# A change to a kernel

A Trainium2 kernel in Tile. Each change is traced through the code before it is run; then its result is given, and at the end why.

## The reference

~~~python
import jax, jax.numpy as jnp
from jax import lax
import numpy as np
D_MODEL = 1024
BATCH = 1
SEQ = 2048
DEPTH = 1
CHUNK = 64
POOL_WIDTH = D_MODEL // 2
POOL_GROUPS = 4
POOL_GROUP_DIM = POOL_WIDTH // POOL_GROUPS
POOL_WINDOWS = (2, 4, 8, 16)
CONV_WIDTH = D_MODEL // 2
CONV_K = 31
D_FF = 4 * D_MODEL
IN_COLS = POOL_WIDTH + 2 * CONV_WIDTH + 2 * D_MODEL
EPS = 1e-6
kernel_name = "hybrid_pool_conformer_conv_gated_block"
def rmsnorm(x, g):
    xf = x.astype(jnp.float32)
    y = xf * lax.rsqrt(jnp.mean(xf * xf, axis=-1, keepdims=True) + EPS)
    return (y * g.astype(jnp.float32)).astype(x.dtype)
def layernorm(x, g, b):
    xf = x.astype(jnp.float32)
    mu = jnp.mean(xf, axis=-1, keepdims=True)
    var = jnp.mean(jnp.square(xf - mu), axis=-1, keepdims=True)
    y = (xf - mu) * lax.rsqrt(var + EPS)
    return (y * g.astype(jnp.float32) + b.astype(jnp.float32)).astype(x.dtype)
def trailing_mean_minus_self(u, window):
    uf = u.astype(jnp.float32)
    c = jnp.cumsum(uf, axis=1)
    c_prev = jnp.pad(c, ((0, 0), (window, 0), (0, 0)))[:, : u.shape[1], :]
    count = jnp.minimum(jnp.arange(1, u.shape[1] + 1, dtype=jnp.float32), float(window))
    mean = (c - c_prev) / count[None, :, None]
    return (mean - uf).astype(u.dtype)
def pool_mixer(u, pool_w, pool_scale, w_pool_out):
    groups = jnp.split(u, POOL_GROUPS, axis=-1)
    pooled = jnp.stack([trailing_mean_minus_self(g, w) for g, w in zip(groups, POOL_WINDOWS)], axis=2)
    mixed = jnp.einsum('bsgc,gcd->bsgd', pooled, pool_w)
    mixed = mixed.reshape(u.shape) * pool_scale
    return mixed @ w_pool_out
def conformer_conv(glu_in, conv_w, conv_b, ln_g, ln_b, w_conv_out):
    a, gate = jnp.split(glu_in, 2, axis=-1)
    v = a * jax.nn.sigmoid(gate)
    rhs = conv_w.astype(v.dtype)[:, None, :]
    v = lax.conv_general_dilated(v, rhs, window_strides=(1,), padding=[(CONV_K - 1, 0)],
                                 dimension_numbers=('NWC', 'WIO', 'NWC'),
                                 feature_group_count=CONV_WIDTH) + conv_b
    v = layernorm(v, ln_g, ln_b)
    v = jax.nn.silu(v)
    return v @ w_conv_out
def setup_inputs(seed: int = 0) -> dict:
    key = jax.random.key(seed)
    ks = jax.random.split(key, 20)
    L, D = DEPTH, D_MODEL
    nrm = lambda k, shape, fan_in: jax.random.normal(k, shape, jnp.float32) * (fan_in ** -0.5)
    gain = lambda k, shape: 1.0 + 0.05 * jax.random.normal(k, shape, jnp.float32)
    return {
        "x": jax.random.normal(ks[0], (BATCH, SEQ, D), jnp.float32),
        "norm_mix_pre": gain(ks[1], (L, D)),
        "w_in": nrm(ks[2], (L, D, IN_COLS), D),
        "pool_w": nrm(ks[3], (L, POOL_GROUPS, POOL_GROUP_DIM, POOL_GROUP_DIM), POOL_GROUP_DIM),
        "pool_scale": gain(ks[4], (L, POOL_WIDTH)),
        "w_pool_out": nrm(ks[5], (L, POOL_WIDTH, D), POOL_WIDTH),
        "conv_w": nrm(ks[6], (L, CONV_K, CONV_WIDTH), CONV_K),
        "conv_b": 0.02 * jax.random.normal(ks[7], (L, CONV_WIDTH), jnp.float32),
        "conv_ln_g": gain(ks[8], (L, CONV_WIDTH)),
        "conv_ln_b": 0.02 * jax.random.normal(ks[9], (L, CONV_WIDTH), jnp.float32),
        "w_conv_out": nrm(ks[10], (L, CONV_WIDTH, D), CONV_WIDTH),
        "w_o": nrm(ks[11], (L, D, D), D),
        "norm_mix_post": gain(ks[12], (L, D)),
        "norm_mlp_pre": gain(ks[13], (L, D)),
        "w_up": nrm(ks[14], (L, D, D_FF), D),
        "w_down": nrm(ks[15], (L, D_FF, D), D_FF),
        "norm_mlp_post": gain(ks[16], (L, D)),
    }
def reference(x, norm_mix_pre, w_in, pool_w, pool_scale, w_pool_out, conv_w, conv_b,
              conv_ln_g, conv_ln_b, w_conv_out, w_o, norm_mix_post, norm_mlp_pre,
              w_up, w_down, norm_mlp_post):
    for l in range(DEPTH):
        h = rmsnorm(x, norm_mix_pre[l])
        proj = h @ w_in[l]
        u_pool, u_glu, g_a, g_b = jnp.split(
            proj, [POOL_WIDTH, POOL_WIDTH + 2 * CONV_WIDTH, POOL_WIDTH + 2 * CONV_WIDTH + D_MODEL], axis=-1)
        branch_a = pool_mixer(u_pool, pool_w[l], pool_scale[l], w_pool_out[l])
        branch_b = conformer_conv(u_glu, conv_w[l], conv_b[l], conv_ln_g[l], conv_ln_b[l], w_conv_out[l])
        merged = jax.nn.sigmoid(g_a) * branch_a + jax.nn.sigmoid(g_b) * branch_b
        x = x + rmsnorm(merged @ w_o[l], norm_mix_post[l])
        h = rmsnorm(x, norm_mlp_pre[l])
        f = jnp.square(jax.nn.relu(h @ w_up[l])) @ w_down[l]
        x = x + rmsnorm(f, norm_mlp_post[l])
    return x
_drawn_inputs = setup_inputs
def setup_inputs(seed=0):
    import zlib
    import numpy as np
    out = dict(_drawn_inputs(seed))
    spreads = {}
    factors = {'conv_b': 3.583, 'conv_ln_b': 6.818}
    for name, (base, spread) in spreads.items():
        noise = np.random.default_rng([zlib.crc32(name.encode()), seed]).standard_normal(out[name].shape)
        drawn = base * np.exp(spread * noise) if base else spread * noise
        out[name] = __import__('jax').numpy.asarray(drawn.astype(out[name].dtype))
    for name, factor in factors.items():
        out[name] = (out[name] * factor).astype(out[name].dtype)
    return out
~~~

## The kernel

This version passes the check below. Parts that the changes do not touch are left out, as marked.

~~~python
from contextlib import ExitStack, contextmanager, nullcontext
import concourse.bass as bass
import concourse.tile as tile
from concourse import mybir
from concourse._compat import with_exitstack
from concourse.masks import make_identity
F32 = mybir.dt.float32
F32R = mybir.dt.float32r
I32 = mybir.dt.int32
AF = mybir.ActivationFunctionType
ALU = mybir.AluOpType
NOSYNC = mybir.DependencyInfo(mybir.DependencyClass.NoSync, mybir.DependencyReason.SCHED_ONLY)
P = 128
D = 1024
SEQ = 2048
T = 512
TB = 1024
NB = SEQ // TB
DC = D // P
CPS = DC // 2
CW = 512
CC = CW // P
TAPS = 31
DFF = 4096
SLABS = DFF // D
# ... lines 26 to 33 left out
C_PSC = 8
# ... lines 35 to 42 left out
NCONST = C_CW + CC * TAPS
# ... lines 44 to 52 left out
def block_kernel(
# ... lines 54 to 57 left out
    w_pool: bass.AP,
    w_po: bass.AP,
# ... lines 60 to 65 left out
):
# ... lines 67 to 71 left out
    p_dram = pool("dram", 1, space=bass.MemoryType.DRAM)
# ... lines 73 to 80 left out
    def nm(s):
        seq[0] += 1
        return f"{s}_{seq[0]}"
    def mk(pl, tag, dt=F32, shape=(P, TB)):
        return pl.tile(list(shape), dt, tag=tag, name=nm(tag))
    def dram(tag, shape=(P, TB), dt=F32):
        return p_dram.tile(list(shape), dt, tag=nm(tag), name=nm(tag))
# ... lines 88 to 97 left out
    def load(o, src):
        return nc.sync.dma_start(o, src)
    def aside(o, src):
        return nc.gpsimd.dma_start(o, src)
# ... lines 102 to 107 left out
    def ordered(i):
        to = marks.get(mybir.EngineType.PE)
        if to is not None:
            tc.add_manual_dep(i.ins, to.name, NOSYNC, reason="main line")
# ... lines 112 to 128 left out
        last, at = traced[-1], dict(marks)
# ... lines 130 to 140 left out
    nc.gpsimd.memset(inv_d, 1.0 / D)
    inv_c = p_const.tile([P, 1], F32, tag="invc", name="inv_c")
    nc.gpsimd.memset(inv_c, 1.0 / CW)
    vd = [dram("vd", (P, TAPS - 1 + SEQ)) for _ in range(CC)]
    ud = [dram("ud", (P, HALO + SEQ)) for _ in range(CC)]
    def clear_halos():
        zero = mk(p_ws, "ws")[:, : TAPS - 1]
        nc.gpsimd.memset(zero, 0.0)
        for c in range(CC):
            aside(vd[c][:, : TAPS - 1], zero)
            aside(ud[c][:, :HALO], zero[:, :HALO])
    sad, sbd, mad, x1d = (
        {(b, c, t): dram(tag) for b in range(NB) for c in range(CPS) for t in (0, 1)}
        for tag in ("sad", "sbd", "mad", "x1d")
    )
    yd, zd, mxd = (
        {(b, c, p): dram(tag, dt=dt) for b in range(NB) for c in range(CC) for p in parts}
        for tag, dt, parts in (("yd", F32, (0,)), ("zd", F32, (0,)), ("mxd", F32, (0,)))
    )
    fd, lod = {}, {}
    def col(i):
        return cst[:, i : i + 1]
    def split(src, pl, tag):
        hi = mk(pl, tag, F32R)
        lo = mk(pl, tag, F32R)
        nc.scalar.copy(hi, src)
        sub(lo, src, f32(hi))
        return hi, lo
    def split_w(src, n=TB, low=None, home=None):
        hi = mk(*(home or (p_wh, "wh")), F32R)
        lo = mk(*(home or (p_wl, "wl")), F32R)
        nc.scalar.copy(hi[:, :n], src[:, :n])
# ... lines 173 to 178 left out
    def load_w(src, key):
        with tc.high_priority(offset=ahead[0]):
            raw = mk(p_wr, "wr")
            load(raw, src)
            known = kept.get((key, "low"))
            w = split_w(raw) if known is None else None
            if key is None:
                return w
        if w is None:
            with tc.high_priority(offset=260):
                w = split_w(raw, low=known)
        if known is None:
            kept[key, "low"] = dram("kept")
            later.append((kept[key, "low"], f32(w[1])))
        return w
# ... lines 194 to 203 left out
    def matmuls(ps, w, at, rhs, start=True, stop=True, main=True):
        order = passes(len(rhs))
        for n, (wp, k, xp) in enumerate(order):
            i = nc.tensor.matmul(
                ps,
                w[wp][:, (at + k) * P : (at + k + 1) * P],
                rhs[k][xp],
                start=start and n == 0,
                stop=stop and n == len(order) - 1,
                skip_group_check=True,
            )
            if main and n == 0:
                ordered(i)
        return i
    def psum(lab):
        return ps_mm.tile([P, TB], F32, tag="mm", name=nm(lab))
    def cell_rhs(cells):
        return [
            tuple(part[:, c * T : (c + 1) * T] for part in cell) for cell in cells for c in (0, 1)
        ]
    def product(ps, w, cells, start=True, stop=True):
# ... lines 225 to 227 left out
    def half_of(ps, q):
        return ps[q] if isinstance(ps, tuple) else ps[:, q * T : (q + 1) * T]
    def spans(ps):
        if isinstance(ps, tuple):
            return [(slice(q * T, (q + 1) * T), p) for q, p in enumerate(ps)]
        return [(slice(0, TB), ps)]
    def weight_parts(src, key, b, keep, raw):
        s = {}
        def get(q):
            if q not in raw:
                raw[q] = mk(p_wr, "wr")
                load(raw[q], src[q])
            return raw[q]
# ... lines 241 to 262 left out
        def save(i, what, tile):
            kept[key, i, what] = dram("kept")
            later.append((kept[key, i, what], f32(tile)))
# ... lines 266 to 286 left out
    def token_parts(ops, raw, pl, tag, tmp, order=(1, 2, 5, 6, 3, 7, 4)):
# ... lines 288 to 293 left out
        def both(i, cells):
            ops[i] = []
            for j in J:
                ops[i].append(split(cells(j), pl, tag))
# ... lines 298 to 317 left out
    class Parts:
# ... lines 319 to 323 left out
        def some(self, raw, n):
            self.raw = raw
            for _ in range(n):
# ... lines 327 to 331 left out
    class Octet:
# ... lines 333 to 339 left out
        def held(self, ps):
            s = tr()
            mark(nc.scalar.copy(s, ps))
# ... lines 343 to 345 left out
        def run(self, i, then, bg):
# ... lines 347 to 350 left out
            if i in (1, 2, 5):
                self.ps[acc] = psum(self.lab)
# ... lines 353 to 375 left out
    class Plain:
# ... lines 377 to 379 left out
        def get(self, q):
            self.raw[q] = mk(p_wr, "wr")
            load(self.raw[q], self.src[q])
# ... lines 383 to 385 left out
        def weight(self, m, t, k):
# ... lines 387 to 392 left out
            if not t:
                kept[self.key, (1, 2, "21", 4)[q], "low"] = o = dram("kept")
                aside(o, f32(w[1]))
# ... lines 396 to 398 left out
        def run(self, job, then, bg):
# ... lines 400 to 404 left out
            if k == 0:
                self.ps = psum(self.lab)
# ... lines 407 to 411 left out
            elif k:
                self.block[m] = tr()
                mark(nc.scalar.copy(self.block[m], self.ps))
# ... lines 415 to 440 left out
    def root_acc(st, ss, inv_n, at=0, start=None, stop=True):
# ... lines 442 to 497 left out
    def root_short(a, scale):
# ... lines 499 to 516 left out
        h = step(ALU.mult, h, -0.5 * 0.375**3 * scale, a, "s2")
        return step(ALU.add, h, 1.5 * 0.375 * scale, y, "sy")
# ... lines 519 to 542 left out
    def spread_pe(dg, w=None, order=False):
        rb = mk(ps_rb, "rb", F32, (P, T))
        if isinstance(dg, tuple):
# ... lines 546 to 573 left out
    class Squares:
        def __init__(self, tmp):
            self.tmp, self.ss = tmp, None
        def add(self, src, scale=1.0, own=False):
            sq = src if own else mk(*self.tmp)
            nc.scalar.activation(sq, src, AF.Square, scale=scale)
# ... lines 580 to 596 left out
    BIG, TR = (p_big, "big"), (p_tr, "tr")
    W = HALO + TB
    def tr(dt=F32):
        return mk(*TR, dt)
    nc.scalar.activation(small("s1", G), f32(ones)[:, :G], AF.Sigmoid)
    whole = tr()[:, :P]
# ... lines 603 to 606 left out
    ORDER_X = tuple((c, t) for t in (0, 1) for c in (0, 1, 2, 3))
    def gained(dst, src, gain, c):
        for i in (0, 1):
            s = slice(i * T, (i + 1) * T)
            nc.scalar.activation(dst[:, s], src[:, s], AF.Copy, scale=col(gain + 2 * c + i))
    def lazily(make):
        kept = {}
        def get(c, t):
            if (c, t) not in kept:
                kept[c, t] = make(c, t)
            return kept[c, t]
# ... lines 618 to 624 left out
    def first_half(o):
        with tc.high_priority(offset=URGENT):
# ... lines 627 to 630 left out
            load_x(0, x0, ORDER_X[2:CPS])
            for q in (1, 2, 3):
                o.get(q)
            load_x(0, x0, ORDER_X[CPS:])
    class FirstNorm:
        def __init__(self, t, r):
            self.t, self.r = t, r[:, t * T : (t + 1) * T]
        def squares(self):
            sq = Squares(TR)
            for c in range(CPS):
# ... lines 641 to 653 left out
        def spread(self):
            rb = spread_pe(self.dg, order=True)
            nc.scalar.copy(self.r, rb)
            r0[self.t] = rb if self.t == 0 else self.r
    def first_cell(c, t):
        x = x0[c, t]
        for i in (0, 1):
            s = slice(i * T, (i + 1) * T)
            nc.vector.scalar_tensor_tensor(
                x[:, s], x[:, s], col(C_PRE + 2 * c + i), r0[t], op0=ALU.mult, op1=ALU.mult
            )
        return x
    def first_parts(ops, cells):
        for k in (0, 1):
            ops["u", k] = []
            for j in (0, 1):
                c = 2 * k + j
                hi, lo = mk(*BIG, F32R), mk(*BIG, F32R)
                with tc.high_priority(offset=URGENT):
                    gained(hi, x0[c, 0], C_PRE, c)
                    for i in (0, 1):
                        s = slice(i * T, (i + 1) * T)
                        nc.vector.scalar_tensor_tensor(
                            lo[:, s], x0[c, 0][:, s], col(C_PRE + 2 * c + i), f32(hi)[:, s],
                            op0=ALU.mult, op1=ALU.subtract,
                        )
                ops["u", k].append((hi, lo))
                yield
        yield from token_parts(ops, cells, *BIG, TR, (1, 2, 8, 3, 5, 6, 7, 4))
    r_in = {}
    def in_stats(b):
        r = mk(p_ss, "r", F32, (P, W))[:, :TB]
        for t in (0, 1):
            sq = Squares(TR)
            for c in range(CPS):
                x = tr()
# ... lines 690 to 695 left out
            def got(_, rb):
                nc.scalar.copy(r[:, t * T : (t + 1) * T], rb)
            yield from inv_rms_steps([ss], inv_d, TR, 4, got)
        r_in[b] = r
    def input_parts(b, ops):
# ... lines 701 to 706 left out
        yield from token_parts(ops, lazily(make), *BIG, TR)
    def block_out(a, b):
        if b is None:
            return a
        o = tr()
        mark(add(o, a, b))
        return o
    def glu(b, parts):
        def one(u):
            sg = {}
            def sink(m, t, ps, s):
                g = block_out(ps, s)
                if m == 0:
                    sg[t] = g if s is not None else tr()
# ... lines 721 to 733 left out
    def pool_in(b, parts):
        def sink(m, t, ps, s):
            o = block_out(ps, s)
            if o is ps:
                o = tr()
                mark(nc.scalar.copy(o, ps))
# ... lines 740 to 743 left out
    def gate(b, parts, at, to, lab, keep):
        def one(u):
            def sink(m, t, ps, s):
                g = block_out(ps, s)
                o = tr() if g is ps else g
# ... lines 749 to 753 left out
    def conv_steps(b, groups, ahead=True):
        def get(c):
            v = window(TAPS - 1 + TB)
            load(v, vd[c][:, b * TB : b * TB + TAPS - 1 + TB])
            return v
        v = None
        for c in groups:
            if v is None:
                v = get(c)
                yield 1
            nv = None
            acc = mk(p_y, "y")
            for k in range(TAPS):
                wk = col(C_CW + c * TAPS + k)
                if k == 0:
                    nc.vector.tensor_scalar(
                        acc, v[:, :TB], wk, col(C_CB + c), op0=ALU.mult, op1=ALU.add
                    )
                else:
                    nc.vector.scalar_tensor_tensor(
                        acc, v[:, k : k + TB], wk, acc, op0=ALU.mult, op1=ALU.add
                    )
                if ahead and k == 15 and c != groups[-1]:
                    nv = get(c + 1)
                yield
            v = nv
            if c == 0:
                sums[b] = mk(p_ss, "sm")
                nc.vector.tensor_copy(sums[b], acc)
            else:
                add(sums[b], sums[b], acc)
            load(yd[b, c, 0], acc)
            yield
    def norm_steps(b, lag):
        yield 3 if b else 1
        sh, sl = split(sums[b], *TR)
        yield 3 if b else 1
        mu = mk(p_ss, "r", F32, (P, W))[:, :TB]
        y = {}
        def prefetch(c):
            y[c] = tr()
            load(y[c], yd[b, c, 0])
        for c in range(2):
            prefetch(c)
        for t in (0, 1):
            s = slice(t * T, (t + 1) * T)
            rb = mk(ps_rb, "rb", F32, (P, T))
            nc.tensor.matmul(rb, ones, sh[:, s], start=True, stop=False)
            nc.tensor.matmul(rb, ones, sl[:, s], start=False, stop=True)
            nc.scalar.activation(mu[:, s], rb, AF.Copy, scale=1.0 / CW)
        yield 1
        ss = mk(p_ss, "sm")
        for c in range(CC):
            if c + 2 < CC:
                prefetch(c + 2)
            sub(y[c], y[c], mu)
            load(yd[b, c, 0], y[c])
            sq = ss if c == 0 else tr()
            nc.scalar.activation(sq, y[c], AF.Square)
            if c % 2:
                yield 1
            if c:
                add(ss, ss, sq)
        yield lag
        r = mk(p_ss, "r", F32, (P, W))[:, :TB]
        halves = [ss[:, t * T : (t + 1) * T] for t in (0, 1)]
        def got(t, rb):
            nc.scalar.copy(r[:, t * T : (t + 1) * T], rb)
        yield from inv_rms_steps(halves, inv_c, TR, lag, got)
        prefetch(0)
        yield 1
        sg = {}
        for c in range(CC + 1):
            if c < CC:
                if c + 1 < CC:
                    prefetch(c + 1)
                mul(y[c], y[c], r)
                sg[c] = tr()
                nc.scalar.activation(
                    sg[c], y[c], AF.Sigmoid, scale=col(C_LG + c), bias=col(C_LB + c)
                )
                nc.scalar.activation(
                    y[c], y[c], AF.Identity, scale=col(C_LG + c), bias=col(C_LB + c)
                )
            if c:
                mul(y[c - 1], y[c - 1], sg[c - 1])
# ... lines 840 to 850 stand in the diff
            load(s, ud[g][:, b * TB : b * TB + W])
            load(u, ud[g][:, HALO + b * TB : HALO + b * TB + TB])
            return s, u
        s, u = get(0)
        yield 1
        for g in range(CC):
            w, m = WINDOWS[g], 1
            while m < w:
                lo = HALO - (w - 2 * m)
                s2 = window(W) if alone or m in (2, 8) else mk(p_ss, "r", F32, (P, W))
                add(s2[:, lo:], s[:, lo:], s[:, lo - m : W - m])
                s, m = s2, 2 * m
                yield
            if b == 0:
                mul(
                    s[:, HALO : HALO + w],
                    s[:, HALO : HALO + w],
                    cst[:, C_CNT + g * HALO : C_CNT + g * HALO + w],
                )
            nc.vector.scalar_tensor_tensor(
                u, s[:, HALO:], 1.0 / w, u, op0=ALU.mult, op1=ALU.subtract
            )
# ... lines 873 to 891 stand in the diff
        return hi, lo
    def parted(hi, lo):
        nc.scalar.copy(hi, f32(lo))
        sub(lo, f32(lo), f32(hi))
        return hi, lo
    def fetch(d, b):
        with tc.high_priority(offset=60):
            cells = [cell_of(d[b, c, 0], (BIG, BIG)) for c in range(CC)]
            return [parted(*c) for c in cells]
    def fetch_spread(d, b):
        homes = [BIG] * CC + [(p_ws, "ws")] * 2 + [TR] * 2
        cells = [cell_of(d[b, c, 0], (homes[c], homes[CC + c])) for c in range(CC)]
        return [parted(*c) for c in cells]
    def half(cells, t):
        return [tuple(p[:, t * T : (t + 1) * T] for p in hl) for hl in cells]
    def ahead_by_one(keys, fetch_one, n=1):
        coming = []
        for i, k in enumerate(keys):
            while len(coming) <= n and i + len(coming) < len(keys):
                coming.append(fetch_one(keys[i + len(coming)]))
            yield k, coming.pop(0)
    def branch_a(b, mixed, bg):
        def gate_of(k):
            sg = tr()
            with tc.high_priority(offset=150) if b else nullcontext():
                load(sg, sad[(b, *k)])
            return sg
# ... lines 919 to 925 stand in the diff
            mark(i)
            flush()
            with tc.high_priority(offset=URGENT):
                mark(mul(sg, ps, sg))
            load(mad[b, c, t], sg)
            bg()
    def merge(b, bg, made=none):
        z = fetch(zd, b)
        merged = {}
        def gate_of(k):
            sg, ma = tr(), tr()
            with tc.high_priority(offset=100) if b else nullcontext():
                load(sg, sbd[(b, *k)])
                load(ma, mad[(b, *k)])
            return sg, ma
        keys = [(c, t) for c in range(CPS) for t in (0, 1)]
        for (c, t), (sg, ma) in ahead_by_one(keys, gate_of, 1 + b):
            if t == 0:
                w = load_w(w_co[c], ("co", c))
            ps = psum("B")
            for q in (0, 1):
                i = matmuls(ps[:, q * T : (q + 1) * T], w, CC * q, half(z, t))
            mark(i)
            flush()
            mark(mul(sg, ps, sg))
            if b:
                merged[c, t] = mk(*BIG)
                add(merged[c, t], sg, ma)
                made(merged, {(1, 1): 2, (2, 0): 1, (2, 1): 1, (3, 0): 1}.get((c, t), 0))
            else:
                add(sg, sg, ma)
                merged[c, t] = split(sg, *BIG)
            bg()
        return merged
    q2, floors = {}, {}
    def out_proj(b, merged, halves, bg, made, early=none):
        o, x, rbs = {}, {}, {}
        chain = None
        def make(c, t):
            mul(two(o[c, t]), two(o[c, t]), per_token(rbs[t]))
            add(x[c, t], x[c, t], o[c, t])
            aside(x1d[b, c, t], x[c, t])
            gained(o[c, t], x[c, t], C_MPRE, c)
            return o[c, t]
        raw = lazily(make)
        for ts in halves:
            sq = {t: Squares(TR) for t in ts}
            for c in range(CPS):
                ws = [load_w(w_o[c % 2, 2 * (c // 2) + i], ("wo", c, i)) for i in (0, 1)]
                for t in ts:
                    ps = psum("wo")
                    for i in (0, 1):
                        for k in (0, 1):
                            i_mm = matmuls(
                                ps[:, i * T : (i + 1) * T], ws[k], 4 * i,
                                cell_rhs([merged[2 * k + j, t] for j in (0, 1)]),
                                start=k == 0, stop=k == 1,
                            )
                    mark(i_mm)
                    flush()
                    o[c, t] = mk(*BIG)
                    sq[t].add(ps)
                    gained(o[c, t], ps, C_POST, c)
                    bg()
                    if (c, t) == (1, 1):
                        early()
                    if chain is not None:
                        with behind():
                            if next(chain, 0) == 0 and c >= 2:
                                made(raw, 2)
            for t in ts:
                for c in range(CPS):
                    x[c, t] = mk(*BIG)
                    aside(x[c, t], xt[b, c, t])
# ... lines 1000 to 1012 left out
    WO = tuple((o, i) for i in ((1, 2),) for o in (0, 1) for i in (1, 2))
    WO += tuple((o, i) for i in (6, 7, 4, 5, 3) for o in (0, 1))
    def merged_parts(ops, cells):
        raw = lambda c, t: cells[c, t]
        t1, t2 = {}, {}
        def minus(a, b, home=TR):
# ... lines 1019 to 1021 left out
        def part(i, j, x):
            ops.setdefault(i, []).append(split(x, *BIG))
# ... lines 1024 to 1051 left out
        def get(q):
            t = mk(p_wr, "wr")
            load(t, src[q])
            return t
# ... lines 1056 to 1077 left out
    def out_proj_2(b, cells, made):
        o, x, rbs = {}, {}, {}
        sq = {t: Squares(TR) for t in (0, 1)}
        weight = [out_weights(u) for u in (0, 1)]
        ps, held = {}, {}
# ... lines 1083 to 1088 left out
        raw = lazily(make)
        def hold(key, p):
            held[key] = tr()
            mark(nc.scalar.copy(held[key], p))
# ... lines 1093 to 1100 left out
        def fetch_x(t):
            for c in range(CPS):
                x[c, t] = mk(*BIG)
                load(x[c, t], xt[b, c, t])
        def roots(t):
            def got(_, rb):
# ... lines 1107 to 1115 left out
        for n, (u, i) in enumerate(WO):
# ... lines 1117 to 1119 left out
            if i in (1, 2, 5):
                ps[k] = psum("wo")
# ... lines 1122 to 1142 left out
            with behind():
                for _ in range(STEPS.get((u, i), 0)):
# ... lines 1145 to 1148 left out
    def mlp_scale(b, buf):
        st = None
        for t in (0, 1):
            sq = Squares(buf)
            for c in range(0, CPS, 2):
                x = [mk(*buf) for _ in (0, 1)]
# ... lines 1155 to 1178 left out
    def mlp_up(b, parts):
        def one(u):
# ... lines 1181 to 1190 left out
            def sink(m, t, ps, s):
                o = tr()
# ... lines 1193 to 1198 left out
                def keep(i, cell, how=load):
                    fd[b, u, i] = dram("fd")
# ... lines 1201 to 1203 left out
                if b and (m, t) == (0, 0):
                    for k, d in other.items():
# ... lines 1206 to 1209 left out
                        keep(k, d, aside)
                if len(f) == 3 and (1, 0) not in f:
                    d = tr()
# ... lines 1213 to 1217 left out
                    if late:
                        e = f["e"] = tr()
                        add(e, d, f[0, 0])
                        keep("t2", e)
                if late and (m, t) == (1, 0):
                    h = tr()
# ... lines 1224 to 1228 left out
    def chain_of(*gens):
        for g in gens:
            yield from g
    class Lane:
        def __init__(self, rate, *gens):
            self.rate, self.gens, self.credit, self.wait = rate, list(gens), 0, 0
        def __call__(self):
            if self.wait:
                self.wait -= 1
                return
            self.credit += self.rate
            while self.credit >= 1 and self.gens:
                self.credit -= 1
                n = next(self.gens[0], 0)
                if n == 0:
                    self.gens.pop(0)
                    self.credit += 1
                elif n:
                    self.wait, self.credit = n - 1, 0
        def empty(self):
            with behind():
                for g in self.gens:
                    drain(g)
            self.gens = []
    lanes = []
    def bg():
        with behind():
            for lane in lanes:
                lane()
    def drain(gen):
        for _ in gen:
            pass
    def empty():
        for lane in lanes:
            lane.empty()
        lanes.clear()
    def run(*octets, **left):
        run_octets([o for group in octets for o in group], bg, **left)
    ahead[0] = 45
    cells0 = lazily(first_cell)
    parts = Parts(lambda ops: first_parts(ops, cells0))
    o1, o2 = glu(0, parts)
    first_half(o1)
    r = mk(p_ss, "r", F32, (P, W))[:, :TB]
    n0, n1 = (FirstNorm(t, r) for t in (0, 1))
    dve = InOrder(mybir.EngineType.DVE)
    def opening():
        act = InOrder(mybir.EngineType.Activation)
        idle(20, root_psum())
        with tc.high_priority(offset=URGENT):
            parts.step()
            o1.prepare(0, 0, 0)
            parts.need(("u", 0))
            parts.need(("u", 1))
            o1.prepare(0, 0, 1)
            n0.squares()
            o1.prepare(1, 0, 0)
            n1.squares()
        dve()
        o1.run((0, 0, 0), None, none)
        o1.run((0, 0, 1), None, none)
        with tc.high_priority(offset=URGENT):
            n0.sums()
            n0.root()
            o1.prepare(1, 0, 1)
            act()
            o2.prepare(1)
        dve()
        o1.run((1, 0, 0), None, none)
        with tc.high_priority(offset=URGENT):
            n0.spread()
            n1.sums()
            cells0(0, 0), cells0(1, 0)
            parts.need(1)
            n1.root()
        r0[0] = n0.r
        dve()
        o1.run((1, 0, 1), None, none)
        with tc.high_priority(offset=URGENT):
            cells0(2, 0), cells0(3, 0)
            parts.need(2)
            o2.prepare(2)
        dve()
        o2.run(1, None, none)
        with tc.high_priority(offset=URGENT):
            n1.spread()
            cells0(0, 1), cells0(1, 1)
            parts.need(8)
        dve()
        o2.run(2, None, none)
        dve.skip()
        with tc.high_priority(offset=URGENT):
            cells0(2, 1), cells0(3, 1)
            parts.need(3)
        dve()
    opening()
# ... lines 1325 to 1330 stand in the diff
            was(i, *a)
            if i == at:
                f()
        o.run = run
        return o
    def after_glu():
# ... lines 1337 to 1343 stand in the diff
    run_first(o1, then(lambda: lanes.append(stats), then(after_glu, o2, 6)), bg, dve)
    run(
        [then(more, pi)],
        gate(0, parts, 3, sad, "ga", "lows"),
        gate(0, parts, 5, sbd, "gb", "sums"),
# ... lines 1349 to 1354 stand in the diff
    lanes.clear()
    branch_a(0, mixed, parts.step)
    def marked(gen, k):
        yield from gen
        done.add(k)
    def behind_all(gen, *ks):
        while not done.issuperset(ks):
            yield 1
        yield from gen
    rest = [marked(chain_of(*rest), "conv")]
    lanes += [Lane(4, *rest, marked(norm_steps(0, 1), "norm"))]
    def parting():
        lanes[0].rate = 2.2
    def pooling():
        lanes[0].rate = 2.8
        lanes.append(Lane(1.7, pool_steps(1, False)))
        lanes.append(Lane(1.5, behind_all(conv_steps(1, (0, 1, 2, 3)), "conv", ("windows", 1))))
    pi = pool_in(1, parts)[0]
    g1 = glu(1, parts), gate(1, parts, 3, sad, "ga", "lows")
    run(
        [then(pooling, then(parting, pi, 5))],
        g1[0],
        g1[1],
        gate(1, parts, 5, sbd, "gb", "sums"),
    )
    conv1 = lanes.pop()
    empty()
    conv1.rate = 0.5
    lanes.append(conv1)
    merged = merge(0, bg)
    fetched = []
    conv1.rate = 6
    parts = Parts(lambda ops: token_parts(ops, lambda c, t: parts.raw(c, t), *BIG, TR))
    chain = out_proj(
        0, merged, ((0,), (1,)), bg, parts.some, lambda: fetched.extend(fetch_spread(mxd, 1))
    )
    lanes.clear()
    mixed = fetched
    n = [0]
    def step():
        n[0] += 1
        if n[0] <= 3:
            with behind():
                next(chain, None)
        else:
            parts.step()
    parts.need(2)
    branch_a(1, mixed, step)
    conv1.rate = 1.2
    conv1.gens.append(norm_steps(1, 2))
    lanes.append(conv1)
    level = {}
    def level_weights(part, n, home, third=None):
        def get(s, o, home):
            t = home()
            (load if part == 1 else aside)(t, w_down[2 * s + o, part - 1])
            return t
        def kept_as(k, t):
            level[part, k, n] = dram("level")
            aside(level[part, k, n], t)
        a21, a22 = get(n, 1, home), get(n + 2, 1, home)
        yield 1
        a11 = get(n, 0, third or home)
        if part > 1:
            yield
        add(a22, a21, a22)
        kept_as(5, a22)
        yield
        sub(a21, a11, a21)
        kept_as(7, a21)
        yield
        sub(a11, a22, a11)
        kept_as(6, a11)
# ... lines 1428 to 1435 left out
    lanes.append(Lane(1, when_idle(level_weights(2, 0, window, lambda: mk(p_y, "y")), 42)))
# ... lines 1437 to 1441 left out
    empty()
# ... lines 1443 to 1453 left out
    def weight_down(i, s, o, home=None):
        def get(q):
            t = mk(p_wr, "wr")
            load(t, w_down[2 * s + o, q] if isinstance(q, int) else wsum[s, o])
            return t
        def joined(op, p, q):
            t = mk(p_ws, "ws")
            op(t, get(p), get(q))
            if i in (5, 6):
                wsum[s, o] = dram("wsum")
# ... lines 1464 to 1475 left out
    def token_cells(s, i, b, home=TR, hi_home=BIG):
# ... lines 1477 to 1486 left out
        with tc.high_priority(offset=AHEAD):
            cells = []
            for j in (0, 1):
# ... lines 1490 to 1493 left out
                if m is not None:
# ... lines 1495 to 1498 left out
                    if i == 6:
# ... lines 1500 to 1502 left out
                        fd[b, u, "t4"] = dram("fd")
                        aside(fd[b, u, "t4"], t4)
                hi = mk(*hi_home, F32R)
                nc.scalar.copy(hi, t)
                sub(lo, t, f32(hi))
                cells.append((hi, lo))
        return cells
    acc = {}
    def down_product(s, i, b, w, cells):
        first = s == 0 or (s, i, b) == (1, *FILL[1:])
        for o in (0, 1):
            if first and i in SHARED and o and b:
                acc[o, b] = (root_psum(), root_psum())
            elif first:
                acc[o, b] = psum("down")
# ... lines 1518 to 1522 left out
    def last_product(i, o, b, ps):
        k = o, b
        def taken(c):
            c[k] = mk(*BIG)
            for h, p in spans(ps):
                mark(nc.scalar.copy(c[k][:, h], p))
# ... lines 1529 to 1547 left out
    class Finish:
# ... lines 1549 to 1559 left out
        def steps(self, lag, sooner=0):
# ... lines 1561 to 1580 left out
            for c in self.order:
                aside(out[self.b, c, self.t], self.ready[c])
# ... lines 1583 to 1595 left out
    def at_end(f, w, cells):
# ... lines 1597 to 1599 left out
        ps = psum("down")
        first = psum("rb")
# ... lines 1602 to 1608 left out
        def slab(h, s):
            rhs = [tuple(x[:, h * HT : (h + 1) * HT] for x in p) for p in cell_rhs(cells[s])]
            for q in (0, 1):
                to = h * T + q * HT
                matmuls(
                    ps[:, to : to + HT], w[s], 4 * q, rhs,
                    start=s == 0 and q == 0, stop=s == LAST, main=False,
# ... lines 1616 to 1619 left out
        def squared(h):
            sq = mk(*FO)[:, :T].rearrange("p (c t) -> p c t", c=2)
            for i in (0, 1):
                nc.scalar.activation(sq[:, i], at(y, h)[:, i], AF.Square, scale=SQ)
            for i in (0, 1):
                nc.scalar.activation(
                    at(y, h)[:, i], at(y, h)[:, i], AF.Copy, scale=col(C_MPOST + 2 * c + i)
# ... lines 1627 to 1711 left out
    def filler():
        s, i, b = FILL
        cells = fill.pop("cells")
        for o in (0, 1):
            w = weight_down(i, s, o)
            ps = psum("down")
            product(ps, w, cells)
            t = tr()
            mark(nc.scalar.copy(t, ps))
            fill[o, b] = dram("acc")
# ... lines 1722 to 1731 left out
        cell, T = {1: ((0, 0), "T"), 2: ((1, 0), "V")}[part]
        b, at, k = {
            1: (0, 0, cell), 2: (0, SLABS, cell), 3: (1, SLABS, cell),
            5: (1, 0, T + "1"), 6: (1, SLABS, T + "2"), 7: (1, SLABS, T + "3"),
            4: (1, SLABS, T + "4"),
        }[p]
        return fd[b, u + at, k]
    def level_loads(part, p, homes, units=range(SLABS)):
        with tc.high_priority(offset=AHEAD):
            los = [mk(*homes, F32R) for _ in units]
# ... lines 1742 to 1744 left out
    def level_cells():
        def get(u, which):
            b, v = {22: (1, u + SLABS), 12: (1, u), 11: (0, u), 21: (0, u + SLABS)}[which]
            t = mk(*(BIG if u % 2 else FO))
            aside(t, fd[b, v, (1, 0)])
            return t
        def kept_as(k, v, t):
            fd[1, v, k] = dram("fd")
            aside(fd[1, v, k], t)
# ... lines 1754 to 1782 left out
    def level_product(p, w, cells):
        a = {1: "x", 2: "z", 6: "x", 7: "x", 4: "x", 5: "y", 3: "y"}[p]
        if p in (1, 2, 5):
            sums_of[a] = psum("down")
        ps = sums_of[a]
# ... lines 1788 to 1794 left out
        with tc.high_priority(offset=AHEAD):
            if p in (1, 5, 6, 4):
                o = taken_of[p] = mk(*BIG)
                mark(nc.scalar.copy(o, ps))
# ... lines 1799 to 1805 left out
    def level_half(p, n, w, cells):
        a = {1: "x", 2: "z", 6: "x", 7: "x", 4: "x", 5: "y", 3: "y"}[p]
        if p in (1, 2, 5) and n == 0:
            sums_of[a] = psum("down")
        ps = sums_of[a]
# ... lines 1811 to 1822 left out
    def made(whole, n):
        cells.update(whole)
        for _ in range(n):
            merged.step()
    cells.update(merge(1, none, made))
    parts = Parts(lambda ops: token_parts(ops, lambda c, t: parts.raw(c, t), *BIG, TR))
    chain = out_proj_2(1, merged, parts.some)
    lanes += [Lane(1, chain)]
    filler()
    octs = mlp_up(1, parts)
    then(lambda: lanes.extend([Lane(1, chain_of(level_weights(1, 0, fo), level_weights(1, 1, fo), scales()))]), octs[1], 1)
    got = []
    then(lambda: got.append(level_loads(1, LEVEL[0], BIG)), octs[-1], 5)
    then(lambda: got.append(level_loads(1, LEVEL[1], BIG)), octs[-1], 3)
    then(lambda: got.append(level_parts(got.pop(0), 40)), octs[-1], 7)
    run(octs)
    empty()
# ... lines 1840 to 1842 left out
    for n, p in enumerate(LEVEL):
        with behind():
# ... lines 1845 to 1849 left out
            if n + 2 < len(LEVEL):
                coming.append(level_loads(1, LEVEL[n + 2], (BIG, TR, BIG, TR, BIG)[n]))
            else:
                coming.append(token_cells(*jobs[n + 2 - len(LEVEL)], BIG))
# ... lines 1854 to 1856 left out
    at = next(n for n, job in enumerate(jobs) if job[1] in ALONE)
# ... lines 1858 to 1860 left out
    def loads_at(n):
        if n < len(items) and n not in loads:
            loads[n] = True
            if len(items[n]) == 3:
                split_of[n] = token_cells(*items[n], BIG if n < 4 else TR)
            else:
                p, h = items[n]
                loads[n] = level_loads(2, p, BIG if n % 4 < 2 else TR, range(2 * h, 2 * h + 2))
# ... lines 1869 to 1873 left out
    for n, item in enumerate(items[:-SLABS]):
        if len(item) == 2:
            p, h = item
            if n == at:
                lanes += [Lane(2, fin[0, 1].steps(2), fin[1, 1].steps(2))]
# ... lines 1879 to 1895 left out
                load(t, fill[o, 0])
                add(u[o, 0], u[o, 0], t)
        if item == PREPARE:
            lanes.append(Lane(1.2, chain_of(level_weights(2, 1, fo), level_cells())))
        if (s, i, b) == (0, ALONE[0], 0):
            lanes.append(Lane(3, fin[0, 0].steps(2, 150)))
        if n and (i in ALONE or b == 0 or (s, i) == FILL[:2]):
            w = [weight_down(i, s, o) for o in (0, 1)]
        here = split_of.pop(n)
        with behind() if n < 8 else nullcontext():
            for k in (n + 1, n + 2):
                loads_at(k)
            if at - 2 <= n < at:
                loads_at(n + 3)
            if n + 1 == at:
                parts_at(at)
                parts_at(at + 1)
                weights[at] = level_weight(2, *items[at])
        down_product(s, i, b, w, here)
    coming = [split_of[n] for n in range(len(items) - SLABS, len(items)) if n in split_of]
    end = []
    lanes.append(Lane(2, fin[1, 0].first_squares()))
    for n, (s, i, b) in enumerate(END):
        if n == 0:
            acc[0, b] = psum("down")
        end.append(coming.pop(0))
        product(acc[0, b], weight_down(i, s, 0), end[n], start=n == 0, stop=s == LAST)
        if n + 2 < SLABS:
            coming.append(token_cells(*END[n + 2]))
        w = [weight_down(i, n, 1, BIG)] if n == 0 else w + [weight_down(i, n, 1, BIG)]
        if s == LAST:
            last_product(i, 0, b, acc[0, b])
        bg()
    empty()
    at_end(fin[1, 0], w, end)
def kernel(**inputs):
    import numpy as np
    import concourse.bacc as bacc
    from concourse.bass_utils import run_bass_kernel_spmd
    g = {k: np.asarray(a)[0] for k, a in inputs.items()}
    def tiles(w):
        k, m = w.shape
        return w.reshape(k // P, P, m // P, P).transpose(2, 1, 0, 3)
    def pairs(w):
        return tiles(w).reshape(4, 2, P, 4, P).transpose(0, 2, 1, 3, 4)
    def cols(w):
        return w.reshape(-1, P).T
    def octets(w, which):
        t = tiles(w)
        o = [
            [t[2 * pair[m] : 2 * pair[m] + 2, :, 4 * k : 4 * k + 4] for m in (0, 1) for k in (0, 1)]
            for pair in which
        ]
        return np.stack([np.stack(q) for q in o]).transpose(0, 1, 3, 2, 4, 5).reshape(-1, 4, P, D)
    counts = np.stack(
        [w / np.minimum(np.arange(1, HALO + 1, dtype=np.float32), w) for w in WINDOWS]
    ).astype(np.float32)
    params = np.concatenate(
        [
            cols(g["norm_mix_pre"]),
            cols(g["pool_scale"]),
            cols(g["conv_b"]),
            cols(g["conv_ln_g"]),
            cols(g["conv_ln_b"]),
            cols(g["norm_mix_post"]),
            cols(g["norm_mlp_pre"]),
            cols(g["norm_mlp_post"]),
            np.broadcast_to(counts.reshape(1, -1), (P, 4 * HALO)),
            g["conv_w"].reshape(TAPS, CC, P).transpose(2, 1, 0).reshape(P, CC * TAPS),
        ],
        axis=1,
    )
    up_octs = [(4 * s + e, 4 * s + 2 + e) for s in range(SLABS) for e in (0, 1)]
# ... lines 1969 to 1976 stand in the diff
        "w_down": np.concatenate([octets(w, ((0, 2), (1, 3))) for w in g["w_down"].reshape(4, D, D)]),
        "params": params,
    }
    arrays = {k: np.ascontiguousarray(a) for k, a in arrays.items()}
    nc = bacc.Bacc("TRN2", target_bir_lowering=False, num_devices=1, dynamic_dma_scratch_size=1024)
    args = [nc.dram_tensor(k, a.shape, F32, kind="ExternalInput").ap() for k, a in arrays.items()]
    args.append(nc.dram_tensor("out", (NB, CPS, 2, P, TB), F32, kind="ExternalOutput").ap())
    with tile.TileContext(nc) as tc:
        block_kernel(tc, *args)
    r = run_bass_kernel_spmd(nc, [arrays], core_ids=[0])
    y = np.asarray(r.results[0]["out"]).reshape(NB, CPS, 2, P, 2, T)
    return y.transpose(0, 2, 5, 1, 4, 3).reshape(1, SEQ, D)
~~~

## The check

Each version is built for the chip and then run in the instruction-level simulator with its race detector on. The run must end, and the outputs must be finite and agree with the reference within bounds. A version can fail by a data race, a semaphore race, a deadlock, NaN or inf, wrong values, a read of memory that it has not written, or a refusal by the build. The simulator fills memory that was never written with NaN and refuses most reads of bytes that still belong to an earlier tile. Tile gives a tile its slot at its first write; tiles of one tag take their slots in the order in which the code first writes them, while other ready work may be reordered; a deadlock over slots is found when the kernel is built.

## Change 1, to the kernel above

~~~diff
--- before.py
+++ after.py
@@ -840,11 +840,42 @@
                 load(zd[b, c - 1, 0], y[c - 1])
             yield 1
     pw = [p_pw.tile([P, CW], F32R, tag=f"pw{i}", name=f"pw{i}") for i in (0, 1)]
+    wpd = [dram("wpd") for _ in range(CPS)]
     def pool_weight():
         raw = mk(p_wr, "wr")[:, :CW]
         load(raw, w_pool)
+        yield 2
+        for g in range(CC):
+            at = slice(g * P, (g + 1) * P)
+            nc.scalar.activation(raw[:, at], raw[:, at], AF.Copy, scale=col(C_PSC + g))
         nc.scalar.copy(pw[0], raw)
         sub(pw[1], raw, f32(pw[0]))
+        yield
+    def pool_weights():
+        def get(g):
+            t = tr()
+            load(t, w_po[g])
+            return t
+        t = get(0)
+        yield 2
+        for g in range(CC):
+            w = split(t, *TR)
+            if g + 1 < CC:
+                t = get(g + 1)
+            yield 2
+            ps = psum("mix")
+            for h in (0, 1):
+                h = slice(h * T, (h + 1) * T)
+                matmuls(ps[:, h], pw, g, [tuple(p[:, h] for p in w)], main=False)
+            o = tr()
+            nc.scalar.copy(o, ps)
+            yield 1
+            for c in range(CPS):
+                aside(
+                    wpd[c].rearrange("p (q k m) -> p q k m", q=2, k=CC)[:, :, g],
+                    o[:, 2 * c * P : 2 * (c + 1) * P].rearrange("p (q m) -> p q m", q=2),
+                )
+            yield
     def pool_steps(b, alone):
         def get(g):
             s, u = window(W), tr()
@@ -873,19 +904,10 @@
             if g + 1 == CC:
                 done.add(("windows", b))
             yield 1
-            hl = split(u, *TR)
+            load(mxd[b, g, 0], u)
             if g + 1 < CC:
                 s, u = get(g + 1)
             yield 2
-            ps = psum("mix")
-            for t in (0, 1):
-                h = slice(t * T, (t + 1) * T)
-                matmuls(ps[:, h], pw, g, [tuple(p[:, h] for p in hl)], main=False)
-            o = tr()
-            nc.scalar.activation(o, ps, AF.Copy, scale=col(C_PSC + g))
-            yield
-            load(mxd[b, g, 0], o)
-            yield
     def cell_of(d, homes):
         hi, lo = (mk(*home, F32R) for home in homes)
         load(f32(lo), d)
@@ -919,7 +941,7 @@
         keys = [(c, t) for c in range(CPS) for t in (0, 1)]
         for (c, t), sg in ahead_by_one(keys, gate_of, 2):
             if t == 0:
-                w = load_w(w_po[c], ("po", c))
+                w = load_w(wpd[c], ("po", c))
             ps = psum("A")
             for q in (0, 1):
                 i = matmuls(ps[:, q * T : (q + 1) * T], w, CC * q, half(mixed, t))
@@ -1325,6 +1347,7 @@
     clear_halos()
     tail = Lane(1.9, conv_steps(0, (0,)))
     stats = Lane(1, in_stats(1))
+    weighing = Lane(1, pool_weight(), pool_weights())
     def then(f, o, at=4):
         was = o.run
         def run(i, *a):
@@ -1337,7 +1360,7 @@
         ahead[0] = AHEAD
         lanes.append(tail)
     def more():
-        pool_weight()
+        lanes.append(weighing)
         tail.gens.append(chain_of(pool_steps(0, True), conv_steps(0, (1, 2, 3), False)))
         tail.rate = 3
     pi = pool_in(0, parts)[0]
@@ -1349,6 +1372,7 @@
         left=o2,
     )
     stats.empty()
+    weighing.empty()
     rest = tail.gens
     mixed = fetch(mxd, 0)
     parts = Parts(lambda ops: input_parts(1, ops))
@@ -1969,8 +1993,8 @@
     arrays = {
         "xt": g["x"].reshape(NB, 2, T, CPS, 2, P).transpose(0, 3, 1, 5, 4, 2).reshape(NB, CPS, 2, P, TB),
         "w_in": octets(g["w_in"], IN_OCTS),
-        "w_pool": g["pool_w"].transpose(1, 0, 2).reshape(P, CW),
-        "w_po": pairs(g["w_pool_out"]).reshape(4, P, D),
+        "w_pool": g["pool_w"].transpose(2, 0, 1).reshape(P, CW),
+        "w_po": g["w_pool_out"].reshape(CC, P, D),
         "w_co": pairs(g["w_conv_out"]).reshape(4, P, D),
         "w_o": octets(g["w_o"], ((0, 2), (1, 3))),
         "w_up": octets(g["w_up"], up_octs),
~~~

### Trace

1. The hunks in order.
 - `wpd`: four new DRAM tiles, (128, 1024) F32, under unique tags.
 - `pool_weight` becomes a generator. It holds a `wr` tile over `yield 2`, scales its four 128-column blocks by `col(C_PSC + g)`, then fills `pw[0]` and `pw[1]`.
 - `pool_weights` is new. It uses `tr` tiles `t`, `hi`, `lo`, `o` and a `psum("mix")` tile (tag `mm`, 4 KiB, two banks), and makes four `aside` stores into `wpd` per group.
 - `pool_steps` loses its split, matmuls, scaling and two yields; `u` itself goes to `mxd[b, g, 0]`.
 - `branch_a` loads `wpd[c]` instead of `w_po[c]`.
 - A lane `weighing` is built, appended in `more`, and emptied after `run`.
 - The host layouts of `w_pool` and `w_po` change.

2. Algebra first. The reference gives branch_a = sum over g of (pooled_g @ pool_w[g]) * scale_g @ w_po rows g. Folding needs W'_g[c, n] = sum over d of pool_w[g][c, d] * scale[128g + d] * w_po[128g + d, n]. The Trainium skill's TensorE page says a matmul gives lhsT.T @ rhs, so the stationary operand must be [d, c] and the moving one [d, n]. The new host array `transpose(2, 0, 1).reshape(P, CW)` is [d, (g c)]; columns 128g to 128g+127 are [d, c] of group g. `g["w_pool_out"].reshape(CC, P, D)` gives rows 128g + d by 1024 columns. Both orientations match.

3. Does the scale now lie on the right axis? `cols` is `reshape(-1, P).T`, so column `C_PSC + g` holds scale[128g + d] on partition d. The activation multiplies partition d of block g by it, once per block, in place at the same addresses, then `nc.scalar.copy(pw[0], raw)` reads the result. Previously d was the output partition and the scale went on after the product; now d is the contraction partition. It is applied exactly once, since the old `activation(o, ps, AF.Copy, scale=...)` is removed.

4. Layout of `wpd`. `pairs(w).reshape(4, P, D)` was [c][p, (q k m)] with output tile 2c + q, q in 0..1, k in 0..3, m of 128. The store writes `[:, :, g]` of "p (q k m) -> p q k m", a [128, 2, 128] view, from `o[:, 2*c*P : 2*(c+1)*P]` split as (q m).
 - c=0, g=0: o columns 0..127 go to offset 0, 128..255 to offset 512.
 - c=1, g=2: o columns 256..383 go to offset 256, 384..511 to offset 768.
 - c=3, g=3: o columns 768..895 go to 384, 896..1023 to 896.
Each tile gets 4 × 256 = 1024 columns, so all bytes are written once. `matmuls` with `CC * q` as `at` reads column (4q + k) * 128 against `mixed[k]`, the pooled group k. That agrees.

5. Matmul shapes inside `pool_weights`: `pw[...][:, g*128:(g+1)*128]` with rhs `[p[:, h]]` of 512 columns, so each half fills one 2 KiB bank and has its own start on its first pass. Operands are F32R written by `split` and the `pw` copies. Same calls and dtypes as the removed pool product, now on other data. The hi/lo split keeps the precision scheme.

6. Are `pw` and `wpd` complete before their readers? `Lane(1, pool_weight(), pool_weights())` runs its generators in sequence, so `pw` is filled before the first mix matmul is traced. `yield` without a value gives None, which is neither 0 nor a wait, so the lane keeps it. After the run, `weighing.empty()` drains any rest, and only later does `branch_a(0, ...)` call `load_w(wpd[c], ...)`. Every write is therefore traced before the read, and Tile derives the wait for each of the four DMAs into a `wpd` tile. The raised priority on the load in `load_w` cannot pass a data dependency.

7. Second use: in `branch_a(1)`, `kept[("po", c), "low"]` holds the low half made from the same `wpd[c]`, and the raw is reloaded from the same unchanged DRAM. The halves agree.

8. `mxd`: `u` is the result of the in-place `scalar_tensor_tensor`, i.e. sum/w minus self, and its store is issued before `get(g + 1)`. `fetch(mxd, 0)` needs all four groups stored; the lane that stores them, `tail`, has the same rate and two fewer yields per group, so the last store comes earlier in trace order than before. If the tail now reaches further into the convolution, `rest = tail.gens` holds a shorter generator or none, and `chain_of(*rest)` takes either. The removed block held no wait that others rely on: `done.add(("windows", b))` stays ahead of it.

9. Names and API. `mk(...)[:, :CW]`, `split(t, *TR)` and `psum` exist. `.rearrange` on a tensor is a normal view, and integer indexing of dim 2 leaves [p, q, m]. The SBUF side steps partitions only in dim 0, as the skill's SBUF page requires. The DRAM side has 512-byte runs, giving 256 runs per `aside`; spread over 16 engines that is 16 data descriptors each, against 8 for an ordinary (128, 1024) tile. Ring capacity under `dynamic_dma_scratch_size=1024` is not printed; if taken as 1024 bytes per partition, 16-byte descriptors give 64 per partition, above 17.

10. Slots: can the new lane wedge `tr`? Per group the weight lane takes `hi`, `lo`, next `t` and `o`: four. The next `t` is freed only after two further `tr` tiles are written. The pool lane formerly took the next `u` with `hi`, `lo`, `o`, also four per group, with the same form of demand; it now holds one or two whose release needs no later `tr` tile. The joint peak thus rises by about two, while `stats` and the octets use `tr` as well. The depth of `tr` is in lines left out, so this cannot be summed.

11. `wr`: `raw` spans `yield 2`, one skipped call, while octet weights also take `wr`. Its release needs only ACT and DVE work on itself, no later `wr` tile. `behind()` is left out, so an added ordering edge cannot be checked; the printed lines show no cycle.

12. PSUM: the mix tile is opened, written and copied out within one step, so it needs no later `mm` tile to be freed. Its `nc.scalar.copy(o, ps)` carries Tile's wait on the matmuls, so TensorE and ScalarE are not on the banks together.

13. Weighing: algebra, scale axis, column layout and write-before-read order all hold. The riskiest new access is the `branch_a` load of `wpd[c]`, closed by `weighing.empty()` before it plus Tile's tracking. The leftover doubt is slot pressure on `tr` and `wr`, which would appear as a deadlock at build. The forecast is that it passes.

Verdict before the run: it passes the check (chance of passing: 80 in 100).

### Result

The version passed the check.

## Why change 1 passed

A near version produced NaN or inf:

~~~text
NonfiniteError: wpd_196_213 has 32768 nan elements, 25%
~~~

From that version to this one:

~~~diff
--- before.py
+++ after.py
@@ -858,10 +858,10 @@
             return t
         t = get(0)
-        yield 1
+        yield 2
         for g in range(CC):
             w = split(t, *TR)
             if g + 1 < CC:
                 t = get(g + 1)
-            yield 1
+            yield 2
             ps = psum("mix")
             for h in (0, 1):
@@ -870,5 +870,5 @@
             o = tr()
             nc.scalar.copy(o, ps)
-            yield
+            yield 1
             for c in range(CPS):
                 aside(
@@ -1348,4 +1348,5 @@
     tail = Lane(1.9, conv_steps(0, (0,)))
     stats = Lane(1, in_stats(1))
+    weighing = Lane(1, pool_weight(), pool_weights())
     def then(f, o, at=4):
         was = o.run
@@ -1360,9 +1361,6 @@
         lanes.append(tail)
     def more():
-        tail.gens.append(
-            chain_of(
-                pool_weight(), pool_steps(0, True), pool_weights(), conv_steps(0, (1, 2, 3), False)
-            )
-        )
+        lanes.append(weighing)
+        tail.gens.append(chain_of(pool_steps(0, True), conv_steps(0, (1, 2, 3), False)))
         tail.rate = 3
     pi = pool_in(0, parts)[0]
@@ -1375,4 +1373,5 @@
     )
     stats.empty()
+    weighing.empty()
     rest = tail.gens
     mixed = fetch(mxd, 0)
~~~

The easiest place to break is the read of `wpd` in `branch_a(0, mixed, parts.step)`. The four tiles are filled by a generator that advances only when a lane is called, and `run` does not promise to exhaust a lane. After it, `rest = tail.gens` carries unfinished steps past the first `branch_a`. `weighing = Lane(1, pool_weight(), pool_weights())` is therefore separate, and `weighing.empty()` drains any rest of it before `load_w(wpd[c], ("po", c))` is traced. Tile then sees each store before the load and orders them. Tile derives its dependencies in the order in which instructions are traced, so a write traced after its read supplies nothing to it.

The near version chained `pool_weights()` inside `tail` after `pool_steps(0, True)` and had no such drain. Its message fits. A `wpd` tile has 128 × 1024 = 131072 elements. One group's store fills 2 × 128 columns on 128 partitions, 32768 elements, which is exactly 25%. So one of four groups was unwritten at the read. It is likely the last, since groups are stored in order and the leftover went into `rest`; the message does not give the index.

The fold itself also holds: `transpose(2, 0, 1)` puts d on partitions for the contraction, `col(C_PSC + g)` scales by d, and the rearranged store reproduces the (q k m) layout. The chip itself: not run.

The trace in hindsight. Step 6 decided it: every `wpd` write is traced before the `wpd` reads, exactly what the near version lacked. Step 10 is false where it says the next `t` is "freed only after two further `tr` tiles": after `t = get(g + 1)` come `o`, then the next `hi` and `lo`, so three. Its open doubt on `tr` depth, and step 11's on `wr` and `behind()`, rested on left-out lines; the result settles that no deadlock arises in this build. Step 9's ring capacity was a guess about an unprinted reading of `dynamic_dma_scratch_size`; the result settles only that the checker accepted it. Steps 2 to 4 on algebra, scale axis and layout agree with the matching outputs.

To carry over. When a precomputation moves into a lane-driven generator, check that its writes are traced, by a line that drains that generator or by enough lane calls, before the first read of its DRAM tiles is traced. A lane's rate alone does not ensure it.
